# A change to a kernel

A Trainium2 kernel in Tile. Each change is traced through the code before it is run; then its result is given, and at the end why.

## The inputs

From the reference program:

~~~python
D_MODEL = 2048
BATCH = 1
SEQ = 256
DEPTH = 1
GRID_W = 64
CTX_LEN = 256
D_MIX = D_MODEL
HG_WIDTH = D_MIX // 2
HG_HEADS = 8
HG_DK = HG_WIDTH // HG_HEADS
HG_DV = HG_WIDTH // HG_HEADS
HG_CHUNK = 64
RG_WIDTH = D_MIX - HG_WIDTH
RG_BLOCKS = 8
RG_BW = RG_WIDTH // RG_BLOCKS
RG_CONV = 4
RG_C = 8.0
FFN_CONV = 3
D_FF = 11 * D_MODEL // 4
N_PROJ = 5 * HG_WIDTH + 2 * RG_WIDTH
EPS = 1e-6
kernel_name = "hybrid_hgrn2_rglru_dit_trunk"
_first_inputs = setup_inputs
_narrow_inputs = setup_inputs
~~~

The reference program's inputs, by name, type and shape:

~~~text
x: float32 [1, 256, 2048]
c: float32 [1, 2048]
ctx: float32 [1, 256, 2048]
c_ctx: float32 [2048]
w_mod: float32 [1, 2048, 12288]
b_mod: float32 [1, 12288]
norm_g: float32 [1, 4, 2048]
w_in: float32 [1, 2048, 7168]
hg_lower_bounds: float32 [1, 2, 1024]
hg_norm_g: float32 [1, 1024]
rg_conv_w: float32 [1, 4, 1024]
rg_conv_b: float32 [1, 1024]
rg_wa: float32 [1, 2, 8, 128, 128]
rg_ba: float32 [1, 2, 1024]
rg_wx: float32 [1, 2, 8, 128, 128]
rg_bx: float32 [1, 2, 1024]
rg_lambda: float32 [1, 2, 1024]
w_out: float32 [1, 2048, 2048]
ffn_w_up: float32 [1, 2048, 11264]
ffn_conv_w: float32 [1, 3, 11264]
ffn_conv_b: float32 [1, 11264]
ffn_w_down: float32 [1, 5632, 2048]
~~~

## The kernel

This version passes the check below. Parts that the changes do not touch are left out, as marked.

~~~python
from contextlib import ExitStack
import numpy as np
import concourse.bass as bass
import concourse.tile as tile
from concourse import mybir
from concourse._compat import with_exitstack
F32 = mybir.dt.float32
F32R = mybir.dt.float32r
U8 = mybir.dt.uint8
AF = mybir.ActivationFunctionType
OP = mybir.AluOpType
PSUM = bass.MemoryType.PSUM
D = 2048
KC = D // 128
T = 256
NH = 8
DFF = 11 * D // 4
NJ = DFF // 128
GW = 64
GR = T // GW
EPS = 1e-6
_SM = {}
# ... lines 23 to 27 left out
SMALL = _off
EARLY = [("rx", 0), ("rx", 1), ("rx", 2), ("zf", 0), ("zb", 0), ("v", 0)]
ORDER = [("q", 0), ("zf", 1), ("zb", 1), ("rx", 3), ("v", 1), ("q", 1),
# ... lines 31 to 37 left out
BASE = {"q": 0, "zf": 8, "zb": 16, "v": 24, "g": 32, "rx": 40, "rg": 48}
# ... lines 39 to 57 left out
):
    nc = tc.nc
    ctx.enter_context(tc.manual_schedule())
    pe, act, dve, pool = nc.tensor, nc.scalar, nc.vector, nc.gpsimd
    def sub(t, off, dims):
        return bass.AP(tensor=t.tensor, offset=t.offset + off, ap=[list(t.ap[0])] + dims)
    cp = ctx.enter_context(tc.tile_pool(name="cp", bufs=1))
    wp = ctx.enter_context(tc.tile_pool(name="wp", bufs=1))
    mp = ctx.enter_context(tc.tile_pool(name="mp", bufs=2))
    psm = ctx.enter_context(tc.tile_pool(name="psm", bufs=3, space=PSUM))
    psl = ctx.enter_context(tc.tile_pool(name="psl", bufs=2, space=PSUM))
    pss = ctx.enter_context(tc.tile_pool(name="pss", bufs=1, space=PSUM))
    psx = ctx.enter_context(tc.tile_pool(name="psx", bufs=1, space=PSUM))
    def mbank():
        return psm.tile([128, 512], F32, name="mb", tag="mb")
    def lbank():
        return psl.tile([128, 512], F32, name="lv", tag="lv")
    turn = {"s": 0}
    def sbank(which=None):
        if which is None:
            which = turn["s"] = 1 - turn["s"]
        return pss.tile([128, 512], F32, name="sd", tag=f"sd{which}")
    def xbank():
        return psx.tile([128, 512], F32, name="xb", tag="xb")
    sm = cp.tile([128, SMALL], F32, name="sm")
    nc.sync.dma_start(sm, small)
    def P(name, k=0, n=1):
        o = _SM[name] + k
        return sm[:, o:o + n]
    ident = cp.tile([128, 128], F32, name="ident")
    masks = cp.tile([128, 7, 128], U8, name="masks")
    sel = cp.tile([4, 2], F32, name="sel")
    ones = cp.tile([128, 1], F32, name="ones")
    dve.memset(ones, 1.0)
    entries = []
    gens = []
    halves = []
    fetched, ring = {}, {}
    state = {"next": 0, "split": 0, "fetch": 0}
    H = 1024
    LATER = object()
    BACK = ("rg_all", "mod2_all", "mod2_sum", "norms", "mix_gen", "transposes", "gate2", "second_norm", "gate_rows",
            "first_norm")
    RING = 3
    DEPTH = 4
    LEAD = 2
    def add_entry(**e):
        e["half0"] = len(halves)
        e["nh"] = e.get("nh", 2)
        halves.extend((len(entries), h) for h in range(e["nh"]))
        entries.append(e)
    def fetch(upto=None):
        while state["fetch"] < (upto or len(entries)):
            j = state["fetch"]
            if j >= RING:
                e = entries[j - RING]
                if state["next"] <= j - RING if e["nh"] == 0 else state["split"] < e["half0"] + e["nh"]:
                    return
            fetched[j] = wp.tile([128, D], F32, name="wf", tag="wf", bufs=RING)
            n = entries[j]["nh"] * H or D
            nc.sync.dma_start(fetched[j][:, :n], entries[j]["src"])
            state["fetch"] += 1
    def split_to(k, lo=dve):
        while state["split"] <= min(k, len(halves) - 1):
            j, h = halves[state["split"]]
            if j not in fetched or (entries[state["next"]]["nh"] == 0 and j > state["next"] + 1):
                return
            wh = wp.tile([128, H], F32R, name="wh", tag="wh", bufs=DEPTH)
            wl = wp.tile([128, H], F32R, name="wl", tag="wl", bufs=DEPTH)
            w = fetched[j][:, h * H:(h + 1) * H]
            if entries[j].get("hi") == "dve":
                dve.tensor_copy(wh, w)
            else:
                act.activation(wh, w, AF.Copy)
            lo.tensor_tensor(wl, w, wh.bitcast(F32), op=OP.subtract)
            ring[state["split"]] = (wh, wl)
            state["split"] += 1
            fetch()
    def step(which=None):
        later = []
        for g in which or list(gens):
            try:
                if next(g) is LATER:
                    later.append(g)
            except StopIteration:
                gens.remove(g)
        for g in later:
            try:
                next(g)
            except StopIteration:
                gens.remove(g)
    def alive(*names):
        return [g for g in gens if g.__name__ in names]
    def drain():
        while gens:
            step()
    def run(upto):
        while state["next"] < upto:
            i = state["next"]
            e = entries[i]
            for name in e.get("after", ()):
                while alive(name):
                    step(alive(name))
            for c in range(e["nt"]):
                split_to(e["half0"] + c * e["nh"] // e["nt"] + LEAD)
                if "pre" in e:
                    e["pre"](c)
                step()
                e["mm"](c, (lambda h: ring[e["half0"] + h]) if e["nh"] else fetched[i])
            if e.get("done"):
                e["done"]()
            state["next"] += 1
            fetch()
    def run_group(n):
        i = state["next"]
        ps = [entries[i + b]["view"]() for b in range(n)]
        for kc in range(KC):
            for b in range(n):
                k = entries[i + b]["half0"]
                entries[i + b]["mmk"](ps[b], kc, lambda h: ring[k + h], kc)
        for b in range(n):
            entries[i + b]["done"]()
        state["next"] += n
    def tasks_after(gen):
        gens.insert(sum(g.__name__ not in BACK for g in gens), gen)
    def add_s1(src, h, n, after, view=None, hi="act", order=range(KC)):
        box = {}
        nt = n // 128
        per = KC // nt
        def start():
            box["ps"] = mbank()[:, :n] if view is None else view()
            return box["ps"]
        def mmk(ps, kc, get, i):
            wh, wl = get(kc // 8)
            w = slice(kc % 8 * 128, (kc % 8 + 1) * 128)
            hh, hl = h["hh"][:, kc, :n], h["hl"][:, kc, :n]
            pe.matmul(ps, wh[:, w], hh, start=(i == 0), stop=False)
            pe.matmul(ps, wh[:, w], hl, start=False, stop=False)
            pe.matmul(ps, wl[:, w], hh, start=False, stop=(i == KC - 1))
        def mm(c, get):
            if c == 0:
                start()
            for i in range(c * per, (c + 1) * per):
                mmk(box["ps"], order[i], get, i)
        def done():
            g = after(box["ps"])
            if g is not None:
                tasks_after(g)
        add_entry(src=src, nt=nt, mm=mm, mmk=mmk, view=start, done=done, hi=hi)
    pre = ExitStack()
    hp = tc.tile_pool(name="hp", bufs=1, side="right")
    hpool = hp.__enter__()
    h1 = {"hh": hpool.tile([128, KC, 512], F32R, name="hh"), "hl": hpool.tile([128, KC, 512], F32R, name="hl")}
    lp_ = tc.tile_pool(name="oyp", bufs=1)
    oyp = lp_.__enter__()
    oy = oyp.tile([128, KC, T], F32, name="oy")
    ot, yt = oy[:, :NH, :], oy[:, NH:, :]
    tp = pre.enter_context(tc.tile_pool(name="tp", bufs=1))
    xt = [oy.rearrange("p (k a) t -> p k (a t)", a=2), tp.tile([128, KC // 2, 512], F32, name="xt")]
    def xk(kc, n=1):
        h, k = divmod(kc, KC // 2)
        return xt[h][:, k:k + n, :] if n > 1 else xt[h][:, k, :]
    mod1 = {}
    def add_mod1(g, q, after, whole):
        rows = 2 if whole else 4
        def mm(c, get):
            if q == 0:
                mod1["ps"] = sbank(g // 4)
            ps = mod1["ps"][0:rows, :]
            for k in range(4):
                if whole:
                    pe.matmul(ps, cs[:, :, 4 * q + k], get[:, k * 512:(k + 1) * 512],
                              start=(q == 0 and k == 0), stop=(q == 3 and k == 3))
                    continue
                wh, wl = get(k // 2)
                cc = c4[:, 4 * q + k, :]
                s = slice(k % 2 * 512, (k % 2 + 1) * 512)
                pe.matmul(ps, cc, wh[:, s], start=(q == 0 and k == 0), stop=False)
                pe.matmul(ps, cc, wl[:, s], start=False, stop=(q == 3 and k == 3))
        def done():
            if q == 3:
                tasks_after(after(mod1["ps"], sel if rows == 4 else ident[0:2, 0:2]))
        add_entry(src=wmod[g, q], nt=1, nh=0 if whole else 2, mm=mm, done=done)
    s1 = cp.tile([128, 2, KC], F32, name="s1")
    sh1 = cp.tile([128, 2, KC], F32, name="sh1")
    def mod1_sums(ps, sel):
        n = sel.shape[0]
        sb = tp.tile([4, 512], F32, name="msb", tag="msb", bufs=2)[0:n, :]
        act.activation(sb, ps[0:n, :], AF.Copy)
        yield
        if n == 4:
            yield
        for j in range(4):
            pe.matmul(ps[:, 2 * j:2 * j + 2], sb[:, j * 128:(j + 1) * 128], sel, start=True, stop=True)
        yield
        return ps[:, 0:8].rearrange("p (j w) -> p w j", w=2)
    def mod1_shift(g):
        def gen(ps, sel):
            v = yield from mod1_sums(ps, sel)
            b = P("bm", 4 * g, 4)[:, None, :].to_broadcast([128, 2, 4])
            dve.tensor_tensor(sh1[:, :, 4 * g:4 * g + 4], v, b, op=OP.add)
        return gen
    def mod1_scale(g):
        def h1_gen(ps, sel):
# ... lines 262 to 267 left out
            if g:
                yield
            while not xdone:
                yield
            for kc in range(4 * g, 4 * g + 4):
                f = tp.tile([128, 512], F32, name="hf", tag="hf", bufs=2)
                for w in range(2):
                    t = slice(w * 256, (w + 1) * 256)
                    act.activation(h1["hh"][:, kc, t], xk(kc)[:, t], AF.Identity,
                                   bias=sh1[:, w, kc:kc + 1], scale=s1[:, w, kc:kc + 1])
                    (pool if 0 < g < 3 else dve).tensor_scalar(
                        f[:, t], xk(kc)[:, t], s1[:, w, kc:kc + 1], sh1[:, w, kc:kc + 1], op0=OP.mult, op1=OP.add)
                dve.tensor_tensor(h1["hl"][:, kc, :], f, h1["hh"][:, kc, :].bitcast(F32), op=OP.subtract)
                if kc % 2:
                    yield
# ... lines 283 to 285 left out
    def add_early(g, third):
        def mm(c, get):
            wh, wl = get(0)
            b = 2 * third + c
            if g == 0:
                early[b] = (mbank, mbank, mbank, lbank, lbank, xbank)[b]()
            for k in range(4):
                kc = 4 * g + k
                w = slice(c * 512 + k * 128, c * 512 + (k + 1) * 128)
                pe.matmul(early[b], wh[:, w], h1["hh"][:, kc, :], start=(kc == 0), stop=False)
                pe.matmul(early[b], wh[:, w], h1["hl"][:, kc, :], start=False, stop=False)
                pe.matmul(early[b], wl[:, w], h1["hh"][:, kc, :], start=False, stop=(kc == KC - 1))
        def done():
            if g == 3:
                for b in range(2 * third, 2 * third + 2):
                    name, i = EARLY[b]
                    tasks_after(rx_raw(i, early[b]) if name == "rx" else raw(name, early[b]))
        add_entry(src=wearly[g, third], nt=2, nh=1, mm=mm, done=done, after=("h1_gen",))
    due = iter((15, 17, 19, 23, 25, 27, 29, 31, 32, 32, 32, 32))
    todo = [(g, third) for g in range(4) for third in range(3)]
    n = next(due)
    for i in range(32):
        g, q = divmod(i, 4)
        g, kind = divmod(g, 2)
        add_mod1(4 * kind + g, q, (mod1_shift, mod1_scale)[kind](g), i < 16)
        while todo and n == i + 1:
            add_early(*todo.pop(0))
            n = next(due, None)
    n_start = len(entries)
    afters = {
        "rx": lambda b, ps: rx_raw(b, ps), "rg": lambda b, ps: rgate_gen(b, ps), "zf": lambda h, ps: z_gen(h, 0, ps),
        "zb": lambda h, ps: z_gen(h, 1, ps), "v": lambda h, ps: v_gen(h, ps), "q": lambda h, ps: q_gen(h, ps),
        "g": lambda h, ps: g_gen(h, ps)}
    for i, (name, b) in enumerate(ORDER):
        add_s1(win[i], h1, 512 if name in ("rx", "zf", "zb", "v") else 256,
               lambda ps, name=name, b=b: afters[name](b, ps), hi="dve" if name == "rg" else "act")
    n_close = len(entries) - 2
    n_g = len(entries)
    mix = {}
    last = [0, 1, 2, 3, 4, 5, 8, 9, 10, 11, 12, 13, 14, 15, 6, 7]
    for n in range(KC):
        add_s1(wout[n], mix, 256, lambda ps, n=n: out_gen(n, ps), order=last if n == 0 else range(KC))
    n_out = len(entries)
    h2 = {}
    upbox = {}
    def up_view(j, half):
        def f():
            upbox[j, half] = (mbank, lbank)[half]()[:, :T + 2]
            return upbox[j, half]
        return f
    for j in range(NJ):
        add_s1(wup[j], h2, T + 2, lambda ps: None, view=up_view(j, 0))
        add_s1(wup[NJ + j], h2, T + 2, lambda ps, j=j: up_gen(j), view=up_view(j, 1))
    n_up = len(entries)
    dn = {}
    def down_mm(half, kc, tb, wh, wl, ns=(0, 1)):
        ah, al = dn[half * NJ + kc]
        t = slice(tb * 128, (tb + 1) * 128)
        for a, w, first, last in ((ah, wh, True, False), (ah, wl, False, False), (al, wh, False, True)):
            for n in ns:
                s = slice(n * 512, (n + 1) * 512)
                pe.matmul(dn["ps" + str(half)][tb * 2 + n], a[:, t], w[:, s],
                          start=(kc == 0 and first), stop=(kc == NJ - 1 and last))
    def add_down(half, u):
        def mm(c, get):
            kc = 2 * u + c
            if u == 0 and c == 0:
                dn["ps" + str(half)] = [lbank(), lbank(), sbank(), sbank()] if half == 0 else \
                    [xbank(), mbank(), mbank(), mbank()]
            last = u >= NJ // 2 - 2 and half == 1
            if not last:
                for tb in range(2):
                    down_mm(half, kc, tb, *get(c))
                dn.pop(half * NJ + kc)
            elif u == NJ // 2 - 2:
                dn["w", c] = get(c)
            else:
                for ns in (((0, 1),), ((0,), (1,)))[c]:
                    for k in range(4):
                        down_mm(half, NJ - 4 + k, c, *(dn["w", k] if k < 2 else get(k - 2)), ns)
                    for n in ns:
                        final(c, n)
        def pre(c):
            k = half * NJ + 2 * u + c + 2
            if k < 2 * NJ:
                act_split(k)
        def done():
            if u == NJ // 2 - 1:
                if half == 0:
                    tasks_after(down_gen())
        add_entry(src=wdn[half, u], nt=2, mm=mm, done=done, pre=pre)
    for half in range(2):
        for u in range(NJ // 2):
            add_down(half, u)
    nc.sync.dma_start(sel, sel_d)
    fetch()
    def load_x(q):
        nc.sync.dma_start(xk(4 * q, 4), xs[:, 4 * q:4 * q + 4, :])
    load_x(0)
    nc.sync.dma_start(ident, ident_d)
    mf32 = tp.tile([128, 7 * 128], F32, name="mf32")
    cs = cp.tile([128, 2, KC], F32, name="cs")
    c4 = cp.tile([128, KC, 4], F32R, name="c4")
    sg = tp.tile([128, 32], F32, name="csg")
# ... lines 390 to 395 left out
    lb = cp.tile([128, 2 * NH], F32, name="lb")
    oml = cp.tile([128, 2 * NH], F32, name="oml")
    sp4, sp8 = P("c", 0, 16), P("c", 16, 16)
    def gate_consts():
        ss_ = tp.tile([128, 16], F32, name="lbs")
        se = tp.tile([128, 16], F32, name="lbe")
        sr = tp.tile([128, 16], F32, name="lbr")
        la = tp.tile([128, 16], F32, name="la")
        lu = tp.tile([128, 16], F32, name="lu")
        lz = tp.tile([128, 16], F32, name="lz")
        lp = tp.tile([128, 16], F32, name="lp")
# ... lines 407 to 433 left out
    dummy = cp.tile([128, 1], F32, name="dummy")
    def sqrt_table():
        act.activation(dummy, ones, AF.Sqrt)
    def rsqrt(dst, src, scale, t1, t2):
        dve.tensor_scalar(t1, src, scale, EPS, op0=OP.mult, op1=OP.add)
        act.activation(t2, t1, AF.Sqrt)
        dve.reciprocal(dst, t2)
        dve.tensor_tensor(t2, dst, dst, op=OP.mult)
        dve.scalar_tensor_tensor(t2, t2, -0.5, t1, op0=OP.mult, op1=OP.mult)
        dve.scalar_tensor_tensor(dst, t2, 1.5, dst, op0=OP.add, op1=OP.mult)
    rq = cp.tile([128, 3, 16], F32, name="rq")
    def token_sums(sqs, nb, bank=sbank):
        ps = bank()
        for b in range(nb):
            for i, sq in enumerate(sqs):
                pe.matmul(ps[:, b:b + 1], sq[:, b * 128:(b + 1) * 128], ones,
                          start=(i == 0), stop=(i == len(sqs) - 1))
        return ps[:, :nb]
    def spread(cols, nb, bank=sbank):
        ps = bank()
        for b in range(nb):
            pe.matmul(ps[:, b * 128:(b + 1) * 128], cols[:, b:b + 1].to_broadcast([128, 128]), ident,
                      start=True, stop=True)
        return ps[:, :nb * 128]
    xdone = []
    def first_norm():
        qs = tp.tile([128, 2, 512], F32, name="qs0")
        for q in range(4):
            if q < 3:
                load_x(q + 1)
            for i in range(4 * q, 4 * q + 4, 2):
                sq = tp.tile([128, 2, 512], F32, name="sq", tag="sq", bufs=2)
# ... lines 466 to 482 left out
        rb0 = tp.tile([128, 512], F32, name="rb0")
        act.activation(rb0, pb, AF.Copy)
        for kc in range(KC):
# ... lines 486 to 490 left out
    def raw(name, ps):
        o = {"zf": 0, "zb": 512, "v": 1024}[name]
        act.activation(oyf[:, o:o + 512], ps, AF.Copy)
        raws[name] = oyf[:, o:o + 512]
        return
        yield
    fdone = set()
    def rx_raw(b, ps):
        if b < 7:
            o = {0: 8, 1: 6, 2: 14, 3: 12, 4: 6, 5: 14, 6: 6}[b] * T
            t = oyf[:, o:o + 512]
        else:
            while NH - 1 not in fdone:
                yield
            t = hq.tile([128, 2, 512], F32, name="f", tag="f", bufs=1)[:, 0, :]
        act.activation(raster(t[:, :T]), colmaj(ps[:, :T]), AF.Copy)
        act.activation(t[:, T:], ps[:, T:], AF.Copy)
        rgsrc[b] = t
    def raster(t):
        return t.rearrange("p (r w) -> p w r", r=GR)
    def colmaj(t):
        return t.rearrange("p (w r) -> p w r", r=GR)
# ... lines 513 to 517 left out
    gg1 = cp.tile([128, KC], F32, name="gg1")
    s2 = cp.tile([128, KC], F32, name="s2")
    sh2 = cp.tile([128, KC], F32, name="sh2")
    mod2 = {}
    def mod2_fetch(u):
        g, kc = divmod(u, KC)
        if 8 + g < 24 and u not in mod2:
            mod2[u] = mp.tile([128, 512], F32, name="wm", tag="wm", bufs=5)
            nc.sync.dma_start(mod2[u], wmod[8 + g, kc // 4][:, (kc % 4) * 512:(kc % 4 + 1) * 512])
    def mod2_acc(g, acc):
        for kc in range(KC):
            u = KC * g + kc
            for ahead in range(5):
                mod2_fetch(u + ahead)
            w = mod2.pop(u)
            cc = cs[:, 0, kc:kc + 1]
            if kc == 0:
                dve.tensor_scalar(acc, w, cc, None, op0=OP.mult)
            else:
                dve.scalar_tensor_tensor(acc, w, cc, acc, op0=OP.mult, op1=OP.add)
            yield
    def mod2_gen():
        for g in range(12):
            acc = mp.tile([128, 512], F32, name="macc", tag="macc", bufs=2)
            yield from mod2_acc(g, acc)
            gens.append(mod2_sum(g, acc))
# ... lines 544 to 547 left out
        ps = xbank()
# ... lines 549 to 574 left out
    ssq = cp.tile([128, 2 * NH], F32, name="ssq")
    hp2_cm = tc.tile_pool(name="hp2", bufs=1, side="right")
    hq = hp2_cm.__enter__()
    pc = hq.tile([128, 2, T], F32, name="pc")
    pool.memset(pc, 1.0)
    wgs = {}
    def wg_fetch(b):
        if b < NH:
            wgs[b] = hq.tile([128, 4, 128], F32, name="wg", tag="wg")
            nc.sync.dma_start(wgs[b], wgate[b])
    ydone = set()
    def rg_all():
        for b in range(NH):
            while b not in rgsrc:
                yield
            yield from rg_chain(b, rgsrc[b].rearrange("p (a t) -> p a t", a=2))
            ydone.add(b)
    def rg_chain(b, x):
        xh, xl, wh, wl = (hq.tile([128, 512], F32R, name=n, tag=n) for n in ("xh", "xl", "gh", "gl"))
        wg = wgs[b].rearrange("p a n -> p (a n)")
        act.activation(wh, wg, AF.Copy)
        pool.tensor_tensor(wl, wg, wh.bitcast(F32), op=OP.subtract)
        wg_fetch(b + 1)
        xc = hq.tile([128, 2, T], F32, name="xc", tag="xc")
# ... lines 599 to 609 left out
        for d in range(2):
            k = 8 * d + b
            r, iv, th, t = (hq.tile([128, 512], F32, name=n, tag=n) for n in ("r", "iv", "th", "t"))
# ... lines 613 to 641 left out
    def rgate_gen(b, ps):
        while b not in ydone:
            yield
        gl = cp.tile([128, T], F32, name="gl", tag="gl", bufs=1)
        act.activation(raster(gl), colmaj(ps), AF.Gelu_apprx_tanh)
        yield
        pool.tensor_tensor(yt[:, b, :], yt[:, b, :], gl, op=OP.mult)
# ... lines 649 to 652 left out
    def z_gen(h, d, ps):
        if d == 0:
            hd[h] = {"f": hq.tile([128, 2, 512], F32, name="f", tag="f", bufs=1) if h else
                     oyf[:, :1024].rearrange("p (a t) -> p a t", a=2),
                     "k": hq.tile([128, 2, 512], F32, name="k", tag="k", bufs=2)}
        f, k = hd[h]["f"], hd[h]["k"]
        act.activation(k[:, d, :], ps, AF.Sigmoid, scale=-1.0)
        act.activation(f[:, d, :], ps, AF.Sigmoid)
        yield
        o, l = oml[:, 8 * d + h:8 * d + h + 1], lb[:, 8 * d + h:8 * d + h + 1]
        dve.tensor_scalar(f[:, d, :], f[:, d, :], o, l, op0=OP.mult, op1=OP.add)
        dve.tensor_scalar(k[:, d, :], k[:, d, :], o, None, op0=OP.mult)
    def v_gen(h, ps):
        if h:
            vt = hq.tile([128, 512], F32, name="vt", tag="vt")
# ... lines 668 to 674 left out
        v = hq.tile([128, 4, 128], F32, name="v", tag="v", bufs=2)
# ... lines 676 to 680 left out
    def q_gen(h, ps):
        while h and h - 1 in hd:
            yield
        q = hq.tile([128, T], F32, name="q", tag="q")
        act.activation(q, ps, AF.Sigmoid)
        yield
        dve.tensor_tensor(q, q, ps, op=OP.mult)
        yield from tree(h, q)
    def tree(h, q):
        f, k, v = hd[h]["f"], hd[h]["k"], hd[h]["v"]
        qa = hq.tile([128, 2, T], F32, name="qa", tag="qa")
        ks = hq.tile([128, T], F32, name="ks", tag="kc", bufs=3)
        ad = hq.tile([128, 2, 128], F32, name="ad", tag="ad")
# ... lines 694 to 706 left out
        kc, qc = {}, {}
        def join(i):
            dve.copy_predicated(ad, masks[:, i:i + 1, :].to_broadcast([128, 2, 128]), levs.pop(i))
        levs = {}
        for i in range(10):
            hh = 1 << i
            n = T // (2 * hh)
            if 1 < i < 9:
# ... lines 715 to 717 left out
                for b in range(2):
                    s = slice(b * 128, (b + 1) * 128)
                    pe.matmul(bank[:, o + b * 128:o + (b + 1) * 128], kc[i - 2][:, s], qc[i - 2][:, s],
                              start=True, stop=True)
                levs[i - 2] = bank[:, o:o + T].rearrange("p (a b) -> p a b", a=2)
                if i == 2:
                    first = bank[:, 0:T]
            if i == 3:
                act.activation(ad.rearrange("p a b -> p (a b)"), first, AF.Copy)
            elif i % 2 and i > 3:
                join(i - 4)
                join(i - 3)
            if i < 7:
                kv = sub(k, 0, [[2 * hh, n], [512 + hh, 2], [1, hh]])
                qv = sub(qa, hh, [[2 * hh, n], [T - hh, 2], [1, hh]])
                kc[i] = hq.tile([128, T], F32, name="kc", tag="kc", bufs=3)
                qc[i] = hq.tile([128, T], F32, name="qc", tag="qc", bufs=3)
                for dst, src in ((kc[i], kv), (qc[i], sub(qa, T, [[2 * hh, n], [hh - T, 2], [1, hh]]))):
                    act.activation(dst.rearrange("p (n a i) -> p n a i", a=2, i=hh), src, AF.Copy)
                yield LATER
                if i == 3:
                    join(0)
                pool.tensor_tensor(kv, kv, sub(tt, 1, [[2, n], [ts - 1, 2], [0, hh]]), op=OP.mult)
                dve.tensor_tensor(qv, qv, sub(tt, 0, [[2, n], [ts + 1, 2], [0, hh]]), op=OP.mult)
                tn = hq.tile([128, 2, n], F32, name=f"tn{i}", tag=f"tn{i % 2}")
                dve.tensor_tensor(tn, sub(tt, 0, [[ts, 2], [2, n]]), sub(tt, 1, [[ts, 2], [2, n]]), op=OP.mult)
                tt, ts = tn, n
                fdone.add(h)
            if i == 9:
                lev2 = lbank()
                pe.matmul(lev2[:, 0:128], k[:, 0, 0:128], qa[:, 0, 128:T], start=True, stop=True)
                pe.matmul(lev2[:, 128:T], k[:, 1, 128:T], qa[:, 1, 0:128], start=True, stop=True)
            yield
        ax = q.rearrange("p (a b) -> p a b", a=2)
# ... lines 752 to 754 left out
        yield
        pcx = lbank()
        for s in range(2):
            for d in range(2):
                pe.matmul(pcx[:, s * T:(s + 1) * T], k[:, d, T + s * 128:T + (s + 1) * 128], qa[:, d, :],
                          start=(d == 0), stop=(d == 1))
        ac = qa
        act.activation(ac.rearrange("p a b -> p (a b)"), pcx, AF.Copy)
        yield
        po = lbank()[:, :T]
        for b in range(2):
            t = slice(b * 128, (b + 1) * 128)
            for i, (vi, m) in enumerate(((2, ac[:, 0, t]), (3, ac[:, 1, t]), (b, ad[:, b, :]), (1 - b, ax[:, 1 - b, :]))):
                pe.matmul(po[:, t], v[:, vi, :], m, start=(i == 0), stop=(i == 3))
        act.activation(ot[:, h, :], po, AF.Copy)
        sq = qa[:, 0, :]
        act.activation(sq, po, AF.Square)
        yield
        pq = lbank()
        for b in range(2):
            pe.matmul(pq[:, b:b + 1], sq[:, b * 128:(b + 1) * 128], ones, start=True, stop=True)
        dve.tensor_copy(ssq[:, 2 * h:2 * h + 2], pq[:, 0:2])
        del hd[h]
        hdone.add(h)
    def head_norm(h0, n):
        s = slice(2 * h0, 2 * (h0 + n))
        rsqrt(rso[:, s], ssq[:, s], 1.0 / 128, rq[:, 0, s], rq[:, 1, s])
    rso = cp.tile([128, 2 * NH], F32, name="rso")
    def g_gen(h, ps):
        sg = cp.tile([128, T], F32, name="gl", tag="gl", bufs=1)
        act.activation(sg, ps, AF.Silu)
        while h not in normed:
            yield
        dve.scalar_tensor_tensor(ot[:, h, :], ot[:, h, :], P("hg", h), sg, op0=OP.mult, op1=OP.mult)
        pb = spread(rso[:, 2 * h:2 * h + 2], 2)
        dve.tensor_tensor(ot[:, h, :], ot[:, h, :], pb, op=OP.mult)
    normed, hdone = set(), set()
    def norms():
        while NH - 2 not in hdone:
            yield
        yield
        head_norm(0, NH - 1)
        normed.update(range(NH - 1))
        while NH - 1 not in hdone:
            yield
        yield
        head_norm(NH - 1, 1)
        normed.add(NH - 1)
    gens.append(norms())
    run(n_close)
    while alive("q_gen", "norms", "rg_all", "rgate_gen", "rx_raw"):
        step()
    hp2_cm.__exit__(None, None, None)
    mix_cm = tc.tile_pool(name="mixp", bufs=1)
    mixp = mix_cm.__enter__()
    mix["hh"] = mixp.tile([128, KC, T], F32R, name="mh")
    mix["hl"] = mixp.tile([128, KC, T], F32R, name="ml")
    def mix_split(k):
        a, b = (raster, colmaj) if k < NH else ((lambda x: x), (lambda x: x))
        hi, lo, v = a(mix["hh"][:, k, :]), a(mix["hl"][:, k, :]), b(oy[:, k, :])
        act.activation(hi, v, AF.Copy)
        (pool if k % 3 == 1 else dve).tensor_tensor(lo, v, hi.bitcast(F32), op=OP.subtract)
    def mix_gen():
        for k in (0, 1, 2, 3, 4, 5, 8, 9, 10, 11, 12, 13, 14, 15):
            mix_split(k)
            if k % 4 == 3:
                yield
    gens.append(mix_gen())
    run(n_g)
    while alive("g_gen", "mix_gen"):
        step()
    mix_split(6)
    mix_split(7)
    hp.__exit__(None, None, None)
    def transposes():
        for tb in range(2):
            for q in range(4):
                pt = sbank()
                for j in range(4):
                    pe.transpose(pt[:, j * 128:(j + 1) * 128], x1[:, 4 * q + j, tb * 128:(tb + 1) * 128], ident)
                act.activation(x1t[:, tb, q * 512:(q + 1) * 512], pt, AF.Copy)
                yield
    def act_split(k):
        kc = k % NJ
        ah, al = (ap_.tile([128, T], F32R, name=n, tag=n, bufs=4) for n in ("ah", "al"))
        act.activation(ah, actt[:, kc, :], AF.Copy)
        dve.tensor_tensor(al, actt[:, kc, :], ah.bitcast(F32), op=OP.subtract)
        dn[k] = (ah, al)
    def up_gen(j):
        while not normed2:
            yield
        t = upp.tile([128, 2, T], F32, name="ut", tag="ut", bufs=2)
        u = mp.tile([128, 512], F32, name="macc", tag="macc", bufs=2).rearrange("p (w t) -> p w t", w=2)
        b = upp.tile([128, 2, 2], F32, name="ub", tag="ub", bufs=2)
        for w in range(2):
            ch = w * NJ + j
            p = upbox.pop((j, w))
            dve.tensor_tensor(u[:, w, :], p[:, :T], rb2, op=OP.mult)
            dve.tensor_scalar(b[:, w, 0:1], p[:, T:T + 1], -1.0, None, op0=OP.mult)
            dve.scalar_tensor_tensor(b[:, w, 1:2], b[:, w, 0:1], fws[:, ch:ch + 1], P("fb", ch), op0=OP.mult, op1=OP.add)
            act.activation(t[:, w, :], u[:, w, :], AF.Identity, bias=b[:, w, 1:2], scale=P("fw", 2 * NJ + ch))
        yield
        for w in range(2):
            ch = w * NJ + j
            dve.scalar_tensor_tensor(t[:, w, 1:], u[:, w, :T - 1], P("fw", ch), t[:, w, 1:], op0=OP.mult, op1=OP.add)
            dve.scalar_tensor_tensor(t[:, w, :T - 1], u[:, w, 1:], P("fw", 4 * NJ + ch), t[:, w, :T - 1],
                                     op0=OP.mult, op1=OP.add)
            e = t[:, w, 0::T - 1]
            w02 = sub(sm, _SM["fw"] + ch, [[4 * NJ, 2]])
            dve.scalar_tensor_tensor(e, w02, b[:, w, 0:1], e, op0=OP.mult, op1=OP.add)
        yield
        act.activation(t[:, 0, :], t[:, 0, :], AF.Gelu_apprx_tanh)
        pool.tensor_tensor(actt[:, j, :], t[:, 0, :], t[:, 1, :], op=OP.mult)
    xq = ctx.enter_context(tc.tile_pool(name="xq", bufs=1, side="right"))
    h2_cm = tc.tile_pool(name="h2p", bufs=1, side="right")
    h2p = h2_cm.__enter__()
    x1 = xq.tile([128, KC, T], F32, name="x1")
    nc.sync.dma_start(x1, xr)
    op_cm = tc.tile_pool(name="op", bufs=1, side="right")
    opp = op_cm.__enter__()
    mg = oy
    sacc = opp.tile([128, T], F32, name="sacc")
    sqs = {}
    def out_gen(n, ps):
        sqs[n] = opp.tile([128, T], F32, name="sqm", tag="sqm", bufs=2) if n else sacc
        act.activation(sqs[n], ps, AF.Square)
        if 0 < n < KC - 1:
            pool.tensor_tensor(sacc, sacc, sqs[n], op=OP.add)
        if n < KC - 1:
            act.activation(mg[:, n, :], ps, AF.Identity, scale=gg1[:, n:n + 1])
        else:
            sqs["last"] = ps
        return
        yield
    run(n_out - 1)
    fws = masks.rearrange("p l t -> p (l t)").bitcast(F32)[:, :2 * NJ]
    pool.tensor_tensor(fws, P("fw", 0, 2 * NJ), P("fw", 2 * NJ, 2 * NJ), op=OP.add)
    pool.tensor_tensor(fws, fws, P("fw", 4 * NJ, 2 * NJ), op=OP.add)
    pool.tensor_scalar(fws, fws, -1.0, None, op0=OP.mult)
    h2["hh"] = h2p.tile([128, KC, T + 2], F32R, name="h2h")
    h2["hl"] = h2p.tile([128, KC, T + 2], F32R, name="h2l")
    v = sh2[:, :, None].to_broadcast([128, KC, 2])
    act.activation(h2["hh"][:, :, T:], v, AF.Copy)
    dve.tensor_tensor(h2["hl"][:, :, T:], v, h2["hh"][:, :, T:].bitcast(F32), op=OP.subtract)
    run(n_out)
    split_to(entries[n_out + 2]["half0"] - 2)
    sqrt_table()
    drain()
    rb = opp.tile([128, T], F32, name="rb2")
    c = rq[:, :, 0:2]
    rsqrt(c[:, 0, :], token_sums([sacc, sqs[KC - 1]], 2), 1.0 / D, c[:, 1, :], c[:, 2, :])
    pb = spread(c[:, 0, :], 2)
    def residual(eng, ks, r=rb):
        s = slice(ks[0], ks[-1] + 1)
        eng.tensor_tensor(mg[:, s, :], mg[:, s, :], r[:, None, :].to_broadcast([128, len(ks), T]), op=OP.mult)
        eng.tensor_tensor(x1[:, s, :], x1[:, s, :], mg[:, s, :], op=OP.add)
    def scaled(ks):
        for n in ks:
            act.activation(h2["hh"][:, n, :T], x1[:, n, :], AF.Identity, scale=s2[:, n:n + 1])
            dve.scalar_tensor_tensor(h2["hl"][:, n, :T], x1[:, n, :], s2[:, n:n + 1],
                                     h2["hh"][:, n, :T].bitcast(F32), op0=OP.mult, op1=OP.subtract)
    residual(dve, range(0, 1), pb)
    act.activation(rb, pb, AF.Copy)
    residual(pool, range(10, 13))
    residual(dve, range(1, 2))
    scaled(range(0, 1))
    act.activation(mg[:, KC - 1, :], sqs["last"], AF.Identity, scale=gg1[:, KC - 1:])
    residual(dve, range(2, 3))
    scaled(range(1, 2))
    residual(dve, range(3, 5))
    scaled(range(2, 3))
    split_to(entries[n_out + 2]["half0"] - 1, lo=pool)
    residual(pool, range(13, 16))
    residual(dve, range(5, 7))
    scaled(range(3, 5))
    residual(dve, range(7, 10))
    scaled(range(5, 16))
    for ks in (range(0, 4), range(4, 8), range(8, 12), range(12, 16)):
        s = slice(ks[0], ks[-1] + 1)
        act.activation(mg[:, s, :], x1[:, s, :], AF.Square)
        if ks[0]:
            pool.tensor_tensor(mg[:, 0:4, :], mg[:, 0:4, :], mg[:, s, :], op=OP.add)
        if ks[0] == 4:
            split_to(entries[n_out + 2]["half0"] + 0)
    qs = mp.tile([128, 512], F32, name="macc", tag="macc", bufs=2)
    pool.tensor_tensor(qs, mg[:, 0:2, :].rearrange("p k t -> p (k t)"), mg[:, 2:4, :].rearrange("p k t -> p (k t)"),
                       op=OP.add)
    normed2 = []
    def second_norm():
        yield
        yield
        yield
        c = rq[:, :, 2:4]
        rsqrt(c[:, 0, :], token_sums([qs[:, :T], qs[:, T:]], 2), 1.0 / D, c[:, 1, :], c[:, 2, :])
        yield
        act.activation(rb2, spread(c[:, 0, :], 2), AF.Copy)
        normed2.append(1)
    gens.append(second_norm())
    run_group(2)
    rb2 = cp.tile([128, T], F32, name="gl", tag="gl", bufs=1)
    op_cm.__exit__(None, None, None)
    mix_cm.__exit__(None, None, None)
    lp_.__exit__(None, None, None)
    ap_ = ctx.enter_context(tc.tile_pool(name="ap", bufs=1, reuse_waits="tile"))
    x1t = ap_.tile([128, 2, D], F32, name="x1t")
    actt = ap_.tile([128, NJ, T], F32, name="actt")
    x1f = x1.rearrange("p k t -> p (k t)")
    gacc = x1f[:, :D]
    up_cm = tc.tile_pool(name="upp", bufs=1, reuse_waits="tile")
    upp = up_cm.__enter__()
    run(n_out + 4)
    gens.append(transposes())
    run(n_out + 12)
    def gate2():
        due = 0.0
        for g in range(4):
            for _ in mod2_acc(12 + g, gacc[:, g * 512:(g + 1) * 512]):
                due += 2.0
                while due >= 1:
                    due -= 1
                    yield
    gens.append(gate2())
    run(n_up - 2)
    act_split(0)
    act_split(1)
    run(n_up)
    drain()
    up_cm.__exit__(None, None, None)
    h2_cm.__exit__(None, None, None)
    dp = ctx.enter_context(tc.tile_pool(name="dp", bufs=1, reuse_waits="tile"))
    gt = dp.tile([128, D], F32, name="gt")
    yg = dp.tile([128, 2, D], F32, name="yg")
    gr = yg[:, 1, :]
    st, base = rso[:, 0:8], rso[:, 8:10]
    def gate_rows():
        nc.sync.dma_start(gt, rows[0:1, :].to_broadcast([128, D]))
        nc.sync.dma_start(gr, rows[1:2, :].to_broadcast([128, D]))
        yield
        for n in range(4):
            s = slice(n * 512, (n + 1) * 512)
            ps = mbank()
            pe.matmul(ps, ones.to_broadcast([128, 128]), gacc[:, s], start=True, stop=True)
            dve.tensor_tensor(gt[:, s], ps, gt[:, s], op=OP.add)
            dve.scalar_tensor_tensor(gt[:, s], gt[:, s], -0.5, gr[:, s], op0=OP.mult, op1=OP.mult)
            yield
    def square(half, tb, n):
        sq = dp.tile([128, 512], F32, name="sqd", tag="sqd", bufs=2)
        k = tb * 4 + half * 2 + n
        act.activation(sq, dn["ps" + str(half)][tb * 2 + n], AF.Square, accum_out=st[:, k:k + 1])
    def gated(half, tb, n):
        s = slice(half * 1024 + n * 512, half * 1024 + (n + 1) * 512)
        dve.tensor_tensor(yg[:, tb, s], dn["ps" + str(half)][tb * 2 + n], gt[:, s], op=OP.mult)
    def down_gen():
        for i in range(4):
            gated(0, *divmod(i, 2))
            yield
            square(0, *divmod(i, 2))
        yield
        for tb in range(2):
            a = base[:, tb:tb + 1]
            dve.tensor_scalar(a, st[:, 4 * tb:4 * tb + 1], 1.0 / D, EPS, op0=OP.mult, op1=OP.add)
            dve.scalar_tensor_tensor(a, st[:, 4 * tb + 1:4 * tb + 2], 1.0 / D, a, op0=OP.mult, op1=OP.add)
    def final(tb, n):
        k = slice(4 + tb, 5 + tb)
        t, r, e, a = rq[:, 0, k], rq[:, 1, k], rq[:, 2, k], base[:, tb:tb + 1]
        if n == 0:
# ... lines 1021 to 1031 left out
        for n in (3, 0, 1, 2):
            s = slice(n * 512, (n + 1) * 512)
            if n == 3:
                act.activation(yg[:, tb, s], yg[:, tb, s], AF.Identity, scale=r)
                pool.tensor_tensor(yg[:, tb, s], yg[:, tb, s], x1t[:, tb, s], op=OP.add)
            else:
                dve.scalar_tensor_tensor(yg[:, tb, s], yg[:, tb, s], r, x1t[:, tb, s],
                                         op0=OP.mult, op1=OP.add)
        for n in (0, 1, 2, 3):
            s = slice(n * 512, (n + 1) * 512)
            (nc.sync, act)[n % 2 * tb].dma_start(out[tb * 128:(tb + 1) * 128, s], yg[:, tb, s])
    sqrt_table()
    gens.append(gate_rows())
    run(len(entries))
    drain()
def _cols(a):
    a = np.asarray(a)
    return a.reshape(-1, 128).T
def _blocks(w):
    k, n = w.shape
    return w.reshape(k // 128, 128, n // 128, 128).transpose(2, 1, 0, 3).reshape(n // 128, 128, k)
def _layout(i):
    x = i["x"][0]
    cm = x.reshape(GR, GW, D).transpose(1, 0, 2).reshape(T, D)
    tok = np.concatenate([cm, i["ctx"][0]], axis=0)
    chan = lambda a: a.reshape(a.shape[0], KC, 128).transpose(2, 1, 0)
    small = np.concatenate([
        _cols(i["c"]), _cols(i["c_ctx"]), _cols(i["norm_g"]), _cols(i["b_mod"]), _cols(i["hg_lower_bounds"]),
# ... lines 1060 to 1079 left out
_INS = ["small", "xs", "xr", "rows", "wmod", "wearly", "win", "wout", "wup", "wdn", "wgate", "ident", "masks", "sel"]
def kernel(**inputs):
# ... lines 1082 to 1088 left out
    for name in _INS:
        a = np.ascontiguousarray(laid[name])
        arrays[f"in_{name}_dram"] = a
        args.append(nc.dram_tensor(f"in_{name}_dram", a.shape, _mybir.dt.from_np(a.dtype), kind="ExternalInput").ap())
    args.append(nc.dram_tensor("out_0_dram", (T, D), _mybir.dt.float32, kind="ExternalOutput").ap())
# ... lines 1094 to 1098 left out
~~~

## The check

Each version is built for the chip and then run in the instruction-level simulator with its race detector on. The run must end, and the outputs must be finite and agree with the reference within bounds. A version can fail by a data race, a semaphore race, a deadlock, NaN or inf, wrong values, a read of memory that it has not written, or a refusal by the build. The simulator fills memory that was never written with NaN and refuses most reads of bytes that still belong to an earlier tile. Tile gives a tile its slot at its first write; tiles of one tag take their slots in the order in which the code first writes them, while other ready work may be reordered; a deadlock over slots is found when the kernel is built. The race detector takes semaphore waits and drains, with what follows from them, as order. Queue order serves between TensorE's matmuls and transposes, except in the row-tile case below; on another engine it does not order a compute instruction's write after an earlier compute instruction's read, whatever the distance. It also counts as data races, when nothing orders them, two engines on one PSUM bank and 32-partition quadrant, reads included; two matmuls from different row tiles of one tiling mode into one bank and quadrant; and two Pool instructions in which different Q7 cores both read or both write the same 16 partitions, the cores being counted from each operand's start partition. A wait on an engine's compute instruction covers its earlier compute instructions. Most reads of SBUF or PSUM bytes last written under another tensor's name are refused, padding included.

## Change 1, to the kernel above

~~~diff
--- before.py
+++ after.py
@@ -101,6 +101,7 @@
     RING = 3
     DEPTH = 4
     LEAD = 2
+    more = {"halves": ()}
     def add_entry(**e):
         e["half0"] = len(halves)
         e["nh"] = e.get("nh", 2)
@@ -122,8 +123,9 @@
             j, h = halves[state["split"]]
             if j not in fetched or (entries[state["next"]]["nh"] == 0 and j > state["next"] + 1):
                 return
-            wh = wp.tile([128, H], F32R, name="wh", tag="wh", bufs=DEPTH)
-            wl = wp.tile([128, H], F32R, name="wl", tag="wl", bufs=DEPTH)
+            pool_, d = (more["wp"], 4) if state["split"] in more["halves"] else (wp, DEPTH)
+            wh = pool_.tile([128, H], F32R, name="wh", tag="wh", bufs=d)
+            wl = pool_.tile([128, H], F32R, name="wl", tag="wl", bufs=d)
             w = fetched[j][:, h * H:(h + 1) * H]
             if entries[j].get("hi") == "dve":
                 dve.tensor_copy(wh, w)
@@ -159,7 +161,7 @@
                 while alive(name):
                     step(alive(name))
             for c in range(e["nt"]):
-                split_to(e["half0"] + c * e["nh"] // e["nt"] + LEAD)
+                split_to(e["half0"] + c * e["nh"] // e["nt"] + e.get("lead", LEAD))
                 if "pre" in e:
                     e["pre"](c)
                 step()
@@ -168,15 +170,16 @@
                 e["done"]()
             state["next"] += 1
             fetch()
-    def run_group(n):
-        i = state["next"]
-        ps = [entries[i + b]["view"]() for b in range(n)]
+    def run_group(n, between):
+        es = entries[state["next"]:state["next"] + n]
+        ps = [e["view"]() for e in es]
         for kc in range(KC):
-            for b in range(n):
-                k = entries[i + b]["half0"]
-                entries[i + b]["mmk"](ps[b], kc, lambda h: ring[k + h], kc)
-        for b in range(n):
-            entries[i + b]["done"]()
+            between(kc)
+            for a, b in ((0, 0), (1, 0), (0, 1)):
+                for p, e in zip(ps, es):
+                    e["mmp"](p, kc, a, b, ring[e["half0"] + kc // 8][a], kc == 0 and a + b == 0, kc == KC - 1 and b == 1)
+        for e in es:
+            e["done"]()
         state["next"] += n
     def tasks_after(gen):
         gens.insert(sum(g.__name__ not in BACK for g in gens), gen)
@@ -194,6 +197,8 @@
             pe.matmul(ps, wh[:, w], hh, start=(i == 0), stop=False)
             pe.matmul(ps, wh[:, w], hl, start=False, stop=False)
             pe.matmul(ps, wl[:, w], hh, start=False, stop=(i == KC - 1))
+        def mmp(ps, kc, a, b, w, first, last):
+            pe.matmul(ps, w[:, kc % 8 * 128:(kc % 8 + 1) * 128], h[("hh", "hl")[b]][:, kc, :n], start=first, stop=last)
         def mm(c, get):
             if c == 0:
                 start()
@@ -203,7 +208,7 @@
             g = after(box["ps"])
             if g is not None:
                 tasks_after(g)
-        add_entry(src=src, nt=nt, mm=mm, mmk=mmk, view=start, done=done, hi=hi)
+        add_entry(src=src, nt=nt, mm=mm, mmp=mmp, view=start, done=done, hi=hi)
     pre = ExitStack()
     hp = tc.tile_pool(name="hp", bufs=1, side="right")
     hpool = hp.__enter__()
@@ -330,13 +335,16 @@
     upbox = {}
     def up_view(j, half):
         def f():
-            upbox[j, half] = (mbank, lbank)[half]()[:, :T + 2]
+            upbox[j, half] = (mbank, xbank if j == 2 else lbank)[half]()[:, :T + 2]
             return upbox[j, half]
         return f
     for j in range(NJ):
         add_s1(wup[j], h2, T + 2, lambda ps: None, view=up_view(j, 0))
         add_s1(wup[NJ + j], h2, T + 2, lambda ps, j=j: up_gen(j), view=up_view(j, 1))
     n_up = len(entries)
+    for i, lead in enumerate((3, 4, 5, 6, 6)):
+        entries[n_out - 5 + i]["lead"] = lead
+    GROUP = 4
     dn = {}
     def down_mm(half, kc, tb, wh, wl, ns=(0, 1)):
         ah, al = dn[half * NJ + kc]
@@ -872,6 +880,8 @@
     nc.sync.dma_start(x1, xr)
     op_cm = tc.tile_pool(name="op", bufs=1, side="right")
     opp = op_cm.__enter__()
+    more["wp"] = opp
+    more["halves"] = range(entries[n_out]["half0"], entries[n_out + 2]["half0"])
     mg = oy
     sacc = opp.tile([128, T], F32, name="sacc")
     sqs = {}
@@ -897,10 +907,9 @@
     act.activation(h2["hh"][:, :, T:], v, AF.Copy)
     dve.tensor_tensor(h2["hl"][:, :, T:], v, h2["hh"][:, :, T:].bitcast(F32), op=OP.subtract)
     run(n_out)
-    split_to(entries[n_out + 2]["half0"] - 2)
     sqrt_table()
     drain()
-    rb = opp.tile([128, T], F32, name="rb2")
+    rb = sacc
     c = rq[:, :, 0:2]
     rsqrt(c[:, 0, :], token_sums([sacc, sqs[KC - 1]], 2), 1.0 / D, c[:, 1, :], c[:, 2, :])
     pb = spread(c[:, 0, :], 2)
@@ -915,42 +924,43 @@
                                      h2["hh"][:, n, :T].bitcast(F32), op0=OP.mult, op1=OP.subtract)
     residual(dve, range(0, 1), pb)
     act.activation(rb, pb, AF.Copy)
-    residual(pool, range(10, 13))
     residual(dve, range(1, 2))
-    scaled(range(0, 1))
+    scaled(range(0, 2))
     act.activation(mg[:, KC - 1, :], sqs["last"], AF.Identity, scale=gg1[:, KC - 1:])
-    residual(dve, range(2, 3))
-    scaled(range(1, 2))
-    residual(dve, range(3, 5))
-    scaled(range(2, 3))
-    split_to(entries[n_out + 2]["half0"] - 1, lo=pool)
-    residual(pool, range(13, 16))
-    residual(dve, range(5, 7))
-    scaled(range(3, 5))
-    residual(dve, range(7, 10))
-    scaled(range(5, 16))
-    for ks in (range(0, 4), range(4, 8), range(8, 12), range(12, 16)):
-        s = slice(ks[0], ks[-1] + 1)
-        act.activation(mg[:, s, :], x1[:, s, :], AF.Square)
-        if ks[0]:
-            pool.tensor_tensor(mg[:, 0:4, :], mg[:, 0:4, :], mg[:, s, :], op=OP.add)
-        if ks[0] == 4:
-            split_to(entries[n_out + 2]["half0"] + 0)
-    qs = mp.tile([128, 512], F32, name="macc", tag="macc", bufs=2)
-    pool.tensor_tensor(qs, mg[:, 0:2, :].rearrange("p k t -> p (k t)"), mg[:, 2:4, :].rearrange("p k t -> p (k t)"),
-                       op=OP.add)
+    residual(dve, range(2, 4))
+    residual(dve, range(4, 6))
+    scaled(range(2, 6))
+    split_to(entries[n_out + GROUP]["half0"] - 2)
+    split_to(entries[n_out + GROUP]["half0"] - 1)
+    residual(dve, range(6, 9))
+    scaled(range(6, 9))
+    def between(kc):
+        if kc == 2:
+            residual(dve, range(9, 12))
+            scaled(range(9, 12))
+        if kc == 5:
+            residual(dve, range(12, 16))
+            scaled(range(12, 16))
+        if kc in (8, 10):
+            split_to(entries[n_out + GROUP]["half0"] + (kc - 8) // 2)
+        if kc >= 12:
+            s = slice(4 * (kc - 12), 4 * (kc - 11))
+            act.activation(mg[:, s, :], x1[:, s, :], AF.Square)
+            if kc > 12:
+                dve.tensor_tensor(mg[:, 0:4, :], mg[:, 0:4, :], mg[:, s, :], op=OP.add)
     normed2 = []
     def second_norm():
         yield
-        yield
-        yield
         c = rq[:, :, 2:4]
         rsqrt(c[:, 0, :], token_sums([qs[:, :T], qs[:, T:]], 2), 1.0 / D, c[:, 1, :], c[:, 2, :])
         yield
         act.activation(rb2, spread(c[:, 0, :], 2), AF.Copy)
         normed2.append(1)
+    run_group(GROUP, between)
+    qs = mp.tile([128, 512], F32, name="macc", tag="macc", bufs=2)
+    dve.tensor_tensor(qs, mg[:, 0:2, :].rearrange("p k t -> p (k t)"), mg[:, 2:4, :].rearrange("p k t -> p (k t)"),
+                      op=OP.add)
     gens.append(second_norm())
-    run_group(2)
     rb2 = cp.tile([128, T], F32, name="gl", tag="gl", bufs=1)
     op_cm.__exit__(None, None, None)
     mix_cm.__exit__(None, None, None)
@@ -962,7 +972,7 @@
     gacc = x1f[:, :D]
     up_cm = tc.tile_pool(name="upp", bufs=1, reuse_waits="tile")
     upp = up_cm.__enter__()
-    run(n_out + 4)
+    run(n_out + 6)
     gens.append(transposes())
     run(n_out + 12)
     def gate2():
~~~

### Trace

1. The diff in order.
 - `more`: redirects chosen halves to another pool.
 - `split_to`: `wh`/`wl` come from `opp` (4 slots) for those halves, else from `wp` (4).
 - `run`: a per-entry lead.
 - `run_group`: four entries, `between(kc)`, products ordered by operand pair.
 - `mmp`: one product.
 - `up_view`: pair j=2 uses `xbank`.
 - Leads 3,4,5,6,6 on the last five `wout` entries; `GROUP = 4`.
 - `more["wp"] = opp`; the split after `run(n_out)` is removed.
 - `rb = sacc`.
 - Residual and scale work regrouped, part moved into `between`, all on DVE.
 - `second_norm`: one leading yield, not three; `qs` formed after the group.
 - `run(n_out + 6)` replaces `run(n_out + 4)`.

2. Weight slots. Let X be `half0` of the last `wout` entry; the up halves start at B = X+2. `more["halves"]` is B..B+3, four tiles each of `wh` and `wl` in `opp`, each tag with four slots. Entry n_out-4 (half0 X-6, lead 4) splits X-2 at c=0, four `wp` tiles after X-6, which the matmuls of c=0 read later in the code. Does this lock? The write sits on ACT (and DVE for `wl`) and waits for PE. PE needs X-6 (already split), `mix`, and an `mb` bank whose reader, `out_gen` of three entries back, was issued long before. No PE operand comes from work queued behind the blocked write, so this is a stall. Entry n_out-3 with lead 5 writes X+1 over X-3, read at c=1: the same argument holds. The last entry reaches X+6 and X+7, over X-2 and X-1, already used.

3. The group's weights. The two explicit splits take B+6 and B+7. `wp` then holds B+4..B+7 and `opp` holds B..B+3, all eight halves for entries n_out..n_out+3. `ring[e["half0"] + kc // 8]` finds each. At kc=8 the split of B+8 can use B+4's slot, last read at kc=7. At kc=10, B+9 can use B+6's slot, also last read at kc=7; even if tied to B+5 it would wait for PE through kc=15, which needs h2 values issued at kc=5. `fetch` of n_out+4 needs n_out+1 fully split, which holds.

4. Products. For each bank (a,b) runs (0,0), (1,0), (0,1). `start` is set once, at kc=0 with a+b=0; `stop` at kc=15 with b=1. The terms are hi·hi, lo·hi, hi·lo, as before. Banks: j=0 and j=1 take two `mb` and two `lv`; four banks, each its own accumulation group. Values agree.

5. Order of h2. Before the loop, `scaled` covers 0..8. At kc=2 it covers 9..11, at kc=5 12..15, each traced before the first matmul of that kc. Residual ranges 0, 1, 2-3, 4-5, 6-8, 9-11, 12-15 cover all sixteen once. `mg[:, 15]` is written by ACT before its residual. Squares at kc=12..15 overwrite `mg` after the residuals read it. Nothing here reads unwritten bytes.

6. `rb = sacc`: `token_sums` reads `sacc`, `pb` follows from it, then ACT writes `rb`. It is one tile, tracked as a write after a read. Closed. Moving `pool` work to DVE is legal.

7. Space. Right: x1 16384, h2 33024, `opp` 3072+32768, total 85248. Left: wp 57344, mp 14336, oy 16384, mix 32768, total 120832. The sum is 206080 of about 212992, leaving 6912 for `cp`. The visible `cp` tiles other than `sm` come to about 3.8 KB; `SMALL` is in left-out lines. The total cannot be formed, so a refusal is possible but not shown.

8. The tasks after the group. `done` of the group inserts `up_gen(0)` and `up_gen(1)`; then `second_norm` is appended. Each up entry has nt = 258//128 = 2, so `step()` runs twice per entry.
 - Step 1 (n_out+4, c=0): both up_gens wait on `normed2`; `second_norm` does its one leading yield.
 - Step 2 (c=1): `token_sums` and `rsqrt`.
 - Step 3 (n_out+5, c=0): the up_gens run first and still wait; then `spread`, `rb2`, `normed2`.
 - Step 4 (c=1): `up_gen(0)` and `up_gen(1)` do stage one, each taking `upp.tile(..., tag="ut", bufs=2)`, written by `act.activation(t[:, w, :], ...)`.
 - `done` of n_out+5 inserts `up_gen(2)` at index 2.
 - Step 5 (n_out+6, c=0): `up_gen(0)` and `up_gen(1)` do stage two, then yield; then `up_gen(2)` does stage one.

9. Is a third `ut` slot there at step 5? `bufs=2`, and tiles t0 and t1 are both live: their last accesses, `act.activation(t[:, 0, :], t[:, 0, :], AF.Gelu_apprx_tanh)` and the Pool product into `actt`, come in stage three at step 6. So ACT's write of t2 waits for t0's release, and t0's release waits for a Gelu that the code puts later on ACT itself. Unlike step 2, the waiter and the work it waits for share one engine. The Trainium skill calls ScalarE's queue strict FIFO, so with ACT kept in code order under `manual_schedule` the Gelu never starts.

10. Did the old timing avoid it? There `up_gen(0)` and `up_gen(1)` began at step 6 (`normed2` set at step 5), stage two at 7, stage three at 8, and `up_gen(2)` was added only after step 8. No third tile was wanted. The change shortens `second_norm` and starts with two up_gens waiting, and nothing adds a slot. The one escape would be the scheduler moving the ready Gelu ahead of the blocked write; `manual_schedule` makes that doubtful.

11. Neighbours. `macc`: u2 follows u0, whose last read is stage two of `up_gen(0)`, earlier in step 5. `ub`: b2 follows b0, also done by then. `xb`: free after `drain()`, read by `up_gen(2)`. `sd`: `token_sums`, `spread` and `transposes` alternate. These close.

12. Weighing. Products, weights and order of h2 hold; space is tight with unseen lines. The fault met first is the `ut` tag: three live tiles on two slots, with ACT waiting on its own later instruction. The forecast is a deadlock over slots, found at the build, unless the scheduler reorders ACT.

Verdict before the run: it deadlocks (chance of passing: 24 in 100).

### Result

The version deadlocked.

~~~text
DeadlockException: Deadlock detected!
Tile wf_8162 (needed by I-8163, InstDMACopy from kernel.py::119) is waiting for a slot of tag 'wf' (without tag= or offset=, a tile's tag is its name) of pool 'wp' (bufs=3); all of that tag's slots are held by wf_7850, wf_7978, wf_8052.
Tile sd_8210 (needed by I-8211, InstMatmult from kernel.py::842) is waiting for a slot of tag 'sd1' of pool 'pss' (bufs=1); all of that tag's slots are held by sd_8127.
Tile ut_8116 (needed by I-8122, InstActivation from kernel.py::863) is waiting for a slot of tag 'ut' (without tag= or offset=, a tile's tag is its name) of pool 'upp' (bufs=2); all of that tag's slots are held by ut_8054, ut_8065.
If the tiles on a line above must be live at the same time, raise bufs= for their tag or give some of them another tag.
  line 1104, in kernel: with _tile.TileContext(nc) as tc:
~~~

## Trying a fix

Step 9 found it: `ut_8116`, needed by I-8122, is the third tile on `bufs=2`, held by `ut_8054` and `ut_8065`, whose Gelus follow on ACT. The `sd_8210` and `wf_8162` lines likely follow from blocked ACT. A third `ut` slot keeps the shortened timing.

~~~diff
--- before.py
+++ after.py
@@ -852,5 +852,5 @@
         while not normed2:
             yield
-        t = upp.tile([128, 2, T], F32, name="ut", tag="ut", bufs=2)
+        t = upp.tile([128, 2, T], F32, name="ut", tag="ut", bufs=3)
         u = mp.tile([128, 512], F32, name="macc", tag="macc", bufs=2).rearrange("p (w t) -> p w t", w=2)
         b = upp.tile([128, 2, 2], F32, name="ub", tag="ub", bufs=2)
~~~

At step 5 only `up_gen(0)` to `up_gen(2)` hold `ut` tiles, and `up_gen(3)` arrives after step 8, so three slots suffice. `macc` and `ub` rotate after stage two. The slot adds 2048 bytes; without `cp` and `ub` this phase needs 196864, below the earlier 206080. A hidden race in the regrouped code or in space reused from `opp` remains the main risk, smaller than the case for passing. Chance of passing: 87 in 100.

The patched version passed the check.

The run confirms that a third `ut` slot cures the deadlock, without added order and with the shortened `second_norm` and the whole change kept; the patched version was not run on a chip. It gives up 2048 bytes per partition. No further deadlock, race or space refusal appeared. The run does not test the reading of the `sd_8210` and `wf_8162` lines apart, though both lines went with the `ut` line.

## Why change 1 failed

The rule that decides the case is stated with the check: a tile takes its slot at its first write, and tiles of one tag are first written in code order. A first write that waits for a slot must therefore not stand ahead, on an engine that keeps its code order, of the instruction that lets the slot go. `up_gen(2)` is inserted by the `done` of entry n_out+5, whatever `normed2` holds. Before the change the group had two entries, so the four steps of n_out+2 and n_out+3 also ran before that `done`: `normed2` was set at the first step of n_out+4, and both earlier generators finished at the second step of n_out+5. With `GROUP = 4` only the four steps of n_out+4 and n_out+5 are left; `normed2` is set at the first step of n_out+5, and both generators have done only stage one when `up_gen(2)` is inserted.

On a chip. The build stops while the instructions are being ordered, so no program exists and nothing reaches a chip.

The trace in hindsight. The forecast was right, by the real cause. Steps 8 and 9 decided it, and step 10 gives the old timing. The fewer yields that step 10 names are not what removed the protection: by the same count, with all three leading yields kept and `GROUP = 4`, `normed2` would be set at step 5 and all three generators would take their `ut` tiles at step 6. Step 1 puts the scale work wholly on DVE, but the `act.activation` in `scaled` stays on ACT; nothing in the case turns on it. The doubt in steps 10 and 12, whether the scheduler would move the Gelu ahead, is settled: it did not. Step 7's space total rested on left-out lines; neither the failing build nor the patched version, with its larger `ut` tag, was refused for space.

To carry over. When a change alters how many steps lie between the start of some generators and the insertion of the next, replay the steps and count the live tiles of each tag against `bufs`. Where the count exceeds `bufs`, check whether the release of the slot depends, on the same engine or through others, on work queued behind the blocked first write.
